# A change to a kernel

A Trainium2 kernel in raw Bass. Each change is traced through the code before it is run; then its result is given, and at the end why.

## The inputs

From the reference program:

~~~python
D_MODEL = 1024
BATCH = 1
SEQ = 512
DEPTH = 2
GRID_W = 64
CTX_LEN = 256
HEAD_DIM = 64
A_HEADS = 8
A_KV_HEADS = 2
A_GROUP = A_HEADS // A_KV_HEADS
A_BLOCK = 128
ROPE_THETA = 10000.0
B_HEADS = 8
NA_ROWS = 8
NA_COLS = 16
C_GROUPS = 4
C_GROUP_W = 128
BRANCH_W = 512
N_BRANCH = 3
D_FF = -(-8 * D_MODEL // (3 * 256)) * 256
IN_SIZES = (A_HEADS * HEAD_DIM, A_KV_HEADS * HEAD_DIM, A_KV_HEADS * HEAD_DIM,
            B_HEADS * HEAD_DIM, B_HEADS * HEAD_DIM, B_HEADS * HEAD_DIM,
            C_GROUPS * C_GROUP_W, N_BRANCH * D_MODEL)
IN_SPLITS = tuple(sum(IN_SIZES[:i + 1]) for i in range(len(IN_SIZES) - 1))
D_IN = sum(IN_SIZES)
DEEPNORM_ALPHA = (2.0 * DEPTH) ** 0.25
DEEPNORM_BETA = (8.0 * DEPTH) ** -0.25
LN_EPS = 1e-6
RMS_EPS = 1e-6
kernel_name = 'hybrid_gqa_natten_fnet_dit_block'
_drawn_inputs = setup_inputs
def setup_inputs(seed: int = 0) -> dict:
    key = jax.random.key(seed)
    ks = jax.random.split(key, 18)
    def nrm(k, shape, s):
        return jax.random.normal(k, shape, jnp.float32) * s
    D = D_MODEL
    return {
        'x': nrm(ks[0], (BATCH, SEQ, D), 1.0),
        'c': nrm(ks[1], (BATCH, D), 1.0),
        'ctx': nrm(ks[2], (BATCH, CTX_LEN, D), 1.0),
        'c_ctx': nrm(ks[3], (D,), 1.0),
        'w_ada': nrm(ks[4], (DEPTH, D, 6 * D), 0.5 * D ** -0.5),
        'b_ada': nrm(ks[5], (DEPTH, 6 * D), 0.02),
        'w_in': nrm(ks[6], (DEPTH, D, D_IN), D ** -0.5),
        'q_norm': 1.0 + nrm(ks[7], (DEPTH, HEAD_DIM), 0.02),
        'k_norm': 1.0 + nrm(ks[8], (DEPTH, HEAD_DIM), 0.02),
        'rpb': nrm(ks[9], (DEPTH, B_HEADS, 2 * NA_ROWS - 1, 2 * NA_COLS - 1), 0.2),
        'w_branch': nrm(ks[10], (DEPTH, N_BRANCH, BRANCH_W, D), BRANCH_W ** -0.5),
        'w_out': nrm(ks[11], (DEPTH, D, D), D ** -0.5 * DEEPNORM_BETA),
        'ln1_g': 1.0 + nrm(ks[12], (DEPTH, D), 0.02),
        'ln1_b': nrm(ks[13], (DEPTH, D), 0.02),
        'w_gu': nrm(ks[14], (DEPTH, D, 2 * D_FF), D ** -0.5),
        'w_down': nrm(ks[15], (DEPTH, D_FF, D), D_FF ** -0.5 * DEEPNORM_BETA),
        'ln2_g': 1.0 + nrm(ks[16], (DEPTH, D), 0.02),
        'ln2_b': nrm(ks[17], (DEPTH, D), 0.02),
    }
def setup_inputs(seed=0):
    import zlib
    import numpy as np
    out = dict(_drawn_inputs(seed))
    spreads = {}
    factors = {'ctx': 7.433,
     'c_ctx': 3.058,
     'b_ada': 5.739,
     'q_norm': 27.648,
     'k_norm': 26.454,
     'rpb': 24.152}
    for name, (base, spread) in spreads.items():
        noise = np.random.default_rng([zlib.crc32(name.encode()), seed]).standard_normal(out[name].shape)
        drawn = base * np.exp(spread * noise) if base else spread * noise
        out[name] = __import__('jax').numpy.asarray(drawn.astype(out[name].dtype))
    for name, factor in factors.items():
        out[name] = (out[name] * factor).astype(out[name].dtype)
    return out
~~~

## The kernel

This version passes the check below. Parts that the changes do not touch are left out, as marked.

~~~python
import concourse.bass as bass
from concourse import mybir
import math
import numpy as np
F32 = mybir.dt.float32
F32R = mybir.dt.float32r
I32 = mybir.dt.int32
ALU = mybir.AluOpType
ACT = mybir.ActivationFunctionType
AX = mybir.AxisListType
DEPTH = 2
D = 1024
LAT, CTX = 512, 256
P = 128
KD = D // P
LT, CT = LAT // P, CTX // P
ALLT = LT + CT
TOK = LAT + CTX
HALF = TOK // 2
HD = 64
HEADS = 8
KV_A = 2
GRID_W, ROWS, WIN = 64, 8, 16
# ... lines 24 to 30 left out
LEAD = 4
ALPHA = (2.0 * DEPTH) ** 0.25
EPS = 1e-6
QSCALE = HD ** -0.5
MASKED = -1e30
# ... lines 36 to 40 left out
ADA_UNITS = 6 * D // P
# ... lines 42 to 44 left out
FILL_STEPS = 3 * KD
BIAS_HALF = BIAS_W // 2
SCORES_AT = ((0, 1024), (0, 768))
# ... lines 48 to 54 stand in the diff
PRIME = 8
ADA_WINDOWS = {("fourier_in", 0): (18, 42), ("values", 0): (42, 48)}
ADA_BESIDE = {("gate_up", 0): (48, 4), ("down", 0): (60, 4), ("gate_up", 1): (72, 3), ("down", 1): (81, 4),
              ("gate_up", 2): (93, 1)}
ADA_PER_PAIR = 6
ADA_FIRST = 18
# ... lines 61 to 67 stand in the diff
class Phase:
    def __init__(self, kind, layer, tiles, unit, units, part=None):
        self.kind, self.layer, self.tiles, self.unit, self.units, self.part = kind, layer, tiles, unit, units, part
        self.width = tiles * P
        self.first, self.chunks = 0, 0
        self.groups = ()
        self.at = {}
def plan():
    phases, unit = [], 0
    def add(kind, layer, tiles, units=0, part=None):
# ... lines 78 to 83 left out
    def add_part(name, layer, part, lead=0):
        first, chunks = PARTS[part]
# ... lines 86 to 110 left out
    for ph in phases:
        ph.at = dict(counts)
# ... lines 113 to 119 left out
def stays(ph, g, i):
    return ph.kind == "bridge" and i >= len(ph.groups[g]) - 2
# ... lines 122 to 126 left out
    return (ph.layer, 0, 0) if ph.kind == "modulate" else (ph.layer, 1, 3) if ph.part == 0 else (ph.layer + 1, 0, 0)
def ends(ph):
    return ph.layer == DEPTH - 1 and ph.part == 1
# ... lines 130 to 143 stand in the diff
            odd = sum(len(tiles) // 2 for tiles in ph.groups)
            got.update({"normed": t - odd, "normed_odd": odd, "turned": n * KD, "h_val": n * KD,
                        "h_hi": n * KD // 2, "h_hi_odd": n * KD // 2, "h_lo": n * KD})
        if ph.part == 0:
            lead = n * LEAD
            got.update({"projected": n * KD, "silu": lead, "hidden": lead, "hidden_hi": lead, "hidden_lo": lead})
        else:
            got["summed"] = n * KD
            if not last:
                got["evacuated"] = KB
# ... lines 154 to 179 left out
def build(nc, x_in, ctx_in, cond, cond_cols, w_first, w_ada, b_ada, stream, qk_gain, norm_rows, bias, ident_in,
          rope_in, dft_ch, dft_lat, dft_ctx, scratch, cond_scratch, out):
    phases, n_units = plan()
    base = (nc.sbuf_base + 63) // 64 * 64
    end = nc.sbuf_top
# ... lines 185 to 196 left out
    h_hi = sb("h_hi", [P, KD, TOK], F32R)
    h_lo = sb("h_lo", [P, KD, TOK], F32R)
# ... lines 199 to 205 left out
    neg_mean = sb("neg_mean", [P, 2, ALLT])
    square_s = sb("square_s", [P, 2, ALLT])
    NH_A = HEADS + KV_A
    var_s = sb("var_s", [P, ALLT * NH_A])
    std_s = sb("std_s", [P, ALLT * NH_A])
    inv_s = sb("inv_s", [P, ALLT * NH_A])
    tmp_s = sb("tmp_s", [P, ALLT * NH_A])
    shift_s = sb("shift_s", [P, ALLT])
# ... lines 214 to 220 left out
    R = cursor[0]
# ... lines 222 to 262 left out
    silu_g = sb("silu_g", [P, 2, TOK], at=R)
# ... lines 264 to 271 left out
    ps = nc.alloc_psum_tensor("ps", [P, 8, 512], F32)
# ... lines 273 to 291 left out
    def S(name):
        if name not in sems:
            sems[name] = nc.alloc_semaphore(name)
        return sems[name]
# ... lines 296 to 299 left out
    def after(ph, n=1):
# ... lines 301 to 303 left out
    def at(ph, name):
        return ph.at.get(name, 0) + (PRIME if name in PRIMED else 0)
# ... lines 306 to 315 left out
    with block:
# ... lines 317 to 450 left out
        def _(act):
# ... lines 452 to 457 left out
            nc.scalar.activation(cond_rows[:, :], cond_rows[:, :], ACT.Silu).then_inc(S("cond_ready"), 1)
# ... lines 459 to 478 left out
            def row_tile(ph, g, i, second):
                t = ph.groups[g][i]
                return span(ROWS_BANK[i % 2], D) if not second and stays(ph, g, i) else xr[:, t, :]
            def squares(ph, g, second, some=slice(None)):
                tiles, of = ph.groups[g], xn_first if ph.kind == "first_norm" else xn
                base = (2 - ends(ph)) * len(ph.groups[0]) * g + second * len(tiles) * (ph.kind == "bridge")
                for i, t in list(enumerate(tiles))[some]:
                    act.wait_ge(S("mean_ready"), at(ph, "mean_ready") + base + i + 1)
                    if second and ph.kind == "bridge":
                        act.wait_ge(S("shifted"), at(ph, "shifted") + len(ph.groups[0]) * g + i + 1)
                    nc.scalar.activation(of[:, slot_of(ph, g, i), :], row_tile(ph, g, i, second), ACT.Square, bias=neg_mean[:, second, t:t + 1],
# ... lines 490 to 499 stand in the diff
            def store(ph, g):
                for i, t in enumerate(ph.groups[g]):
                    act.wait_ge(S("shifted"), at(ph, "shifted") + len(ph.groups[0]) * g + i + 1)
                    dst = out[t, :, :] if ends(ph) else scratch[2 * ph.layer + ph.part + 1, t, :, :]
                    act.dma_start(dst, xr[:, t, :]).then_inc(S("stored"), 16)
            def modulated(ph, g, k):
                layer, part, m = modulated_into(ph)
                a, b = columns_of(ph.groups[g])
                if k == 0:
                    act.wait_ge(S("mods_ready"), MODS_READY[layer, part])
                act.wait_ge(S("turned"), at(ph, "turned") + KD * g + k + 1)
                for x, y, c in by_condition(a, b):
                    some = turned_columns(ph, k, x - a, y - a)
                    last = nc.scalar.activation(some, some, ACT.Identity,
                                                scale=mods_v[:, layer, m + 1, k, c:c + 1],
                                                bias=mods_v[:, layer, m, k, c:c + 1])
                last.then_inc(S("h_val"), 1)
                if k % 2:
                    act.wait_ge(S("h_val"), at(ph, "h_val") + KD * g + k + 1)
                    nc.scalar.activation(h_hi[:, k, a:b], turned_columns(ph, k, 0, b - a), ACT.Copy).then_inc(S("h_hi_odd"), 1)
            def rows_of_input(t):
                return x_in[t * P:(t + 1) * P, :] if t < LT else ctx_in[(t - LT) * P:(t - LT + 1) * P, :]
            def first_norm(ph):
                for t in range(ALLT):
                    if t == ALLT // 2:
                        act.wait_ge(S("first_used"), 1)
                    act.dma_start(xr[:, t, :], rows_of_input(t)).then_inc(S("loaded"), 16)
# ... lines 527 to 555 left out
            def tokens_a(ph):
                bridge = after(ph, -1) if ph.layer else None
                banks, u = token_banks(ph), ph.unit
# ... lines 559 to 588 left out
            def query_parts(ph, c):
                w = ph.width
                for x in range(2):
                    rows = slice(HD * x, HD * x + HD)
                    last = nc.scalar.activation(halves(q_st[1][c][x][rows, 0:w], w), product(qk_bank(c, 0), w, rows), ACT.Copy,
                                                scale=QSCALE)
# ... lines 595 to 779 left out
            def bridge(ph):
                lead = ph.part == 0
                def projected(g, k):
                    a, b = columns_of(ph.groups[g])
                    bank = (KD * g + k) % PRODUCT_BANKS
                    for x, y, c in by_condition(a, b):
                        last = nc.scalar.activation(acc[:, k, x:y], ps[:, bank, x - a:y - a], ACT.Copy,
                                                    scale=mods_v[:, ph.layer, 2, k, c:c + 1])
                    last.then_inc(S("projected"), 1)
                def produced(g, k):
                    u = ph.unit + KD * g + k
                    act.wait_ge(S("unit_done"), u + 1)
                    if u + 2 < n_units:
                        split(u + 2, k % 2)
                    if lead:
                        projected(g, k)
                def gated(g, c):
# ... lines 797 to 803 stand in the diff
                        unit_done(u, n % 2, (lambda: gated(g, n // 2)) if n % 2 == 0 else None)
                        return
# ... lines 806 to 811 stand in the diff
                for k in range(KD):
                    produced(0, k)
                if lead:
# ... lines 815 to 855 stand in the diff
                    for n in range(KB):
                        consumed(0, n)
                        if n == 0:
                            squares(ph, 1, 0)
                        elif n == 2:
                            squares(ph, 1, 1)
                    applied(ph, 1)
                    store(ph, 1)
                if ends(ph):
                    act.wait_ge(S("stored"), at(ph, "stored") + 16 * ph.tiles)
            def gate_up(ph):
                with act.Fori(0, ph.chunks // 2) as i:
                    for c in range(2):
                        def use():
                            act.wait_ge(S("hidden"), at(ph, "hidden") + 2 * i + c - 1)
                            nc.scalar.activation(halves(silu_g[:, c, 0:ph.width], ph.width), product(chunk_bank(ph, c), ph.width), ACT.Silu
                                                 ).then_inc(S("silu"), 1)
# ... lines 873 to 883 left out
        def _(dve):
            prime(dve, ("branch_read", "merged", "hidden", "summed", "added", "ada_used"))
            def ada_three(kind, n):
                for s in range(ADA_SLOTS):
                    dve.wait_ge(ada_ready[s], 16 * (n - ADA_FIRST // ADA_SLOTS) + 16)
                    u = ADA_SLOTS * n + s
                    for c, done in enumerate(("ada_half", "ada_used")):
# ... lines 891 to 894 left out
                        nc.vector.scalar_tensor_tensor(
                            ada_unused[kind][:, :], ada_raw[kind][:, s, :], 1.0, ada_cond[kind][:, c, :],
                            ALU.mult, ALU.mult, accum_out=mods[:, bass.ds(u, 1), c]).then_inc(S(done), 1)
# ... lines 898 to 901 left out
            def ada_window(kind, layer):
                first, end = ADA_WINDOWS[kind, layer]
                n = list(ADA_WINDOWS).index((kind, layer)) + 1
                dve.wait_ge(S("cond_loaded"), 32 + 16 * n)
                with dve.Fori(first // ADA_SLOTS, end // ADA_SLOTS) as i:
                    ada_three(kind, i)
                dve.wait_ge(S("ada_used"), PRIME - ADA_FIRST + end)
                ada_biased(first, end, mods[:, first:end, :])
# ... lines 910 to 954 stand in the diff
                def tile_mean(i):
                    dve.wait_ge(S("added"), at(ph, "added") + base + i + 1)
                    mean(ph, 0, tiles[i])
                for i, t in enumerate(tiles):
                    dve.wait_ge(S("rows_turned"), at(ph, "rows_turned") + base + i + 1)
                    rows = span(ROWS_BANK[i % 2], D)
                    nc.vector.scalar_tensor_tensor(rows if stays(ph, g, i) else xr[:, t, :], xr[:, t, :], ALPHA, rows, ALU.mult, ALU.add,
                                                   accum_out=sum_s[:, 0, t:t + 1]).then_inc(S("added"), 1)
# ... lines 963 to 974 stand in the diff
                def shift(i):
                    t = tiles[i]
                    dve.wait_ge(S("scaled"), at(ph, "scaled") + base + i + 1)
                    scaled = span(ROWS_BANK[i % 2], D) if stays(ph, g, i) else xn[:, slot_of(ph, g, i), :]
                    nc.vector.scalar_tensor_tensor(xr[:, t, :], scaled, inv_s[:, t:t + 1],
                                                   ln_rows[:, 1, :], ALU.mult, ALU.add,
                                                   accum_out=sum_s[:, 1, t:t + 1]).then_inc(S("shifted"), 1)
                def tile_mean(i):
# ... lines 983 to 1001 stand in the diff
                    t = tiles[i]
                    nc.vector.tensor_scalar(of[:, slot_of(ph, g, i), :], xr[:, t, :], inv_s[:, ALLT + t:ALLT + t + 1],
                                            shift_s[:, t:t + 1], ALU.mult, ALU.add).then_inc(S("normed_odd"), 1)
            def parts_of_h(ph, g):
                a, b = columns_of(ph.groups[g])
                def low(k):
                    nc.vector.tensor_tensor(h_lo[:, k, a:b], turned_columns(ph, k, 0, b - a), h_hi[:, k, a:b].bitcast(F32), ALU.subtract
                                            ).then_inc(S("h_lo"), 1)
                for k in range(0, KD, 2):
                    n = (KD * g + k) // 2 + 1
                    dve.wait_ge(S("h_val"), at(ph, "h_val") + KD * g + k + 1)
                    nc.vector.tensor_copy(h_hi[:, k, a:b], turned_columns(ph, k, 0, b - a)).then_inc(S("h_hi"), 1)
                    dve.wait_ge(S("h_hi"), at(ph, "h_hi") + n)
# ... lines 1015 to 1017 left out
            def first_norm(ph):
                dve.wait_ge(S("loaded"), 16 * ALLT)
                for t in range(ALLT):
                    nc.vector.tensor_reduce(sum_s[:, 1, t:t + 1], xr[:, t, :], axis=AX.X, op=ALU.add
                                            ).then_inc(S("summed_x"), 1)
# ... lines 1023 to 1029 stand in the diff
                for s in (1, 4):
                    nc.vector.tensor_scalar(bias_v[:, :, s, :], bias_v[:, :, s, :], 1.0, None, ALU.add
                                            ).then_inc(S("bias_raised"), 1)
                dve.wait_ge(S("bias_raised"), 2)
# ... lines 1034 to 1041 left out
            def tokens_a(ph):
# ... lines 1043 to 1045 left out
                step = chain("rope_step", at(ph, "rope_step"))
# ... lines 1047 to 1064 left out
            def rotate(ph):
                step = chain("rope_step", at(ph, "rope_step") - ROTATE_STEPS)
# ... lines 1067 to 1073 left out
                for t in range(ALLT):
# ... lines 1075 to 1082 left out
                    for a, b, g in parts:
                        for quarter in range(2):
                            def of(v, q):
                                return v.rearrange("p h (a q d) -> p h a q d", a=2, q=2)[:, :, :, q, :]
# ... lines 1087 to 1281 left out
            def chunk_of_hidden(ph, n, c, count, a, b, bank, wide):
                w = b - a
                hi = hid_hi[:, bass.ds(n, 1), a:b].rearrange("p a b -> p (a b)")
                lo = hid_lo[:, bass.ds(n, 1), a:b].rearrange("p a b -> p (a b)")
                up = product(bank, w) if wide else ps[:, bank, 0:w]
                def shaped(x):
                    return halves(x, w) if wide else x
                dve.wait_ge(S("silu"), at(ph, "silu") + count + 1)
                nc.vector.tensor_tensor(up, shaped(silu_g[:, c, 0:w]), up, ALU.mult).then_inc(S("hidden"), 1)
                dve.wait_ge(S("hidden"), at(ph, "hidden") + count + 1)
                nc.vector.tensor_copy(shaped(hi), up).then_inc(S("hidden_hi"), 1)
                dve.wait_ge(S("hidden_hi"), at(ph, "hidden_hi") + count + 1)
                nc.vector.tensor_tensor(shaped(lo), up, shaped(hi.bitcast(F32)), ALU.subtract).then_inc(S("hidden_lo"), 1)
# ... lines 1295 to 1301 left out
            def bridge(ph):
                lead = ph.part == 0
                def produced(g, k):
                    a, b = columns_of(ph.groups[g])
                    bank = (KD * g + k) % PRODUCT_BANKS
                    dve.wait_ge(S("unit_done"), ph.unit + KD * g + k + 1)
                    summed(ph, k, [(acc[:, k, x:y], ps[:, bank, x - a:y - a], mods_v[:, ph.layer, 5, k, c:c + 1])
                                   for x, y, c in by_condition(a, b)])
# ... lines 1310 to 1327 stand in the diff
                    consumed(0, 3)
                    for c in range(LEAD):
                        consumed(1, c)
                    return
                for k in range(KD):
# ... lines 1333 to 1354 stand in the diff
                beside = ada_beside(ph)
                if beside and beside[0] == ADA_UNITS:
                    dve.wait_ge(S("cond_loaded"), 32 + 16 * (len(ADA_WINDOWS) + 1))
                def pair(i, ada):
                    for c in range(2):
                        n = 2 * i + c
                        if ada and ph.first:
                            ada_three("gate_up", beside[0] // ADA_SLOTS + n)
                        elif ada and c:
# ... lines 1364 to 1366 left out
                loaded = beside[1] // (2 if ph.first else 1) if beside else 0
                for i in range(loaded):
                    pair(i, True)
                if (ph.kind, ph.part) == list(ADA_BESIDE)[-1] and beside:
                    end = DEPTH * ADA_UNITS
                    dve.wait_ge(S("ada_used"), PRIME + end - ADA_FIRST)
# ... lines 1373 to 1377 left out
            def down(ph):
                beside, w = ada_beside(ph), ph.width
# ... lines 1380 to 1393 left out
            for ph in phases:
                if (ph.kind, ph.layer) in ADA_WINDOWS and ph.kind != "values":
                    ada_window(ph.kind, ph.layer)
                work = {"first_norm": first_norm, "modulate": modulate, "tokens_a": tokens_a, "values": values,
# ... lines 1398 to 1403 left out
        def _(pe):
# ... lines 1405 to 1438 left out
            def group_columns(u, s, bank, x_hi, x_lo, k_tiles, a, b, ready=lambda k: None, between=lambda k: None):
                for k in range(k_tiles):
                    weights_ready(u, k * P)
                    ready(k)
                    for name in TERMS:
                        w, x = term(name, s, x_hi, x_lo)
                        last = nc.tensor.matmul(ps[:, bank, 0:b - a], w[:, s, k * P:(k + 1) * P], x[:, k, a:b],
                                                start=k == 0 and name == TERMS[0], stop=k == k_tiles - 1 and name == TERMS[-1])
                    between(k)
                return last
# ... lines 1449 to 1461 left out
            def h_ready(ph, g):
                def ready(k):
                    pe.wait_ge(S("h_lo"), at(ph, "h_lo") + KD * g + k + 1)
                return ready
            def turn_columns(ph, g):
                def between(k):
# ... lines 1468 to 1478 left out
            def turn_rows(ph, g):
                chunks, base = ("projected", "summed")[ph.part], len(ph.groups[0]) * g
# ... lines 1481 to 1490 left out
            def fourier_in(ph):
                pe.wait_ge(S("h_lo"), at(ph, "h_lo") - 3)
                ready = h_ready(after(ph, -1), 0)
                for j in range(KB):
                    columns(ph, ph.unit + j, j % 2, fixed(2 * j, True), h_hi, h_lo, KD, ready=ready).then_inc(S("unit_done"), 1)
            def token_rows(u, s, tiles, cols, banks, kk_first, per, free, between=lambda k: None):
                for kk in range(per):
                    k = kk_first + kk
                    weights_ready(u, kk * cols)
                    for t in range(tiles):
# ... lines 1501 to 1508 left out
                        between(kk * tiles + t)
                last.then_inc(S("unit_done"), 1)
            def tokens_a(ph):
                banks, u, first = token_banks(ph), ph.unit, 0
                for units, tiles, cols in ((4, ph.tiles, 512), (2, ALLT, 256)):
                    def free(t):
                        n = first + t
                        if banks[n] in banks[:n]:
                            held = max(m for m in range(n) if banks[m] == banks[n])
# ... lines 1518 to 1523 stand in the diff
                    if ph.layer and cols == 256:
                        for k in range(KD):
                            h_ready(after(ph, -1), 1)(k)
                    for j in range(units):
                        between = turn_columns(after(ph, -1), 1) if ph.layer and cols == 512 and j == 1 else lambda k: None
                        token_rows(u + j, j % 2, tiles, cols, banks[first:], j * per, per, free, between)
                    u += units
                    first += tiles
            def values(ph):
                pe.wait_ge(S("branch_read"), at(ph, "branch_read") - 3)
                columns(ph, ph.unit, 0, fixed(qk_bank(0, 1), True), h_hi, h_lo, KD, width=TOK).then_inc(S("unit_done"), 1)
                pe.wait_ge(S("branch_read"), at(ph, "branch_read") - 2)
                columns(ph, ph.unit + 1, 1, fixed(qk_bank(0, 0), ph.width > LAT), h_hi, h_lo, KD).then_inc(S("unit_done"), 1)
# ... lines 1537 to 1583 left out
            def o_ready(ph):
                def ready(k):
# ... lines 1586 to 1592 left out
            def merge_a(ph):
                for c in range(KD):
# ... lines 1595 to 1599 left out
                    last = columns(ph, u, u % 2, fixed(bank, ph.width > LAT), o_sb[:, :, 0, :], o_sb[:, :, 1, :], KB, first=KB * (c % 2),
                                   ready=o_ready(ph))
# ... lines 1602 to 1766 left out
            def bridge(ph):
                lead = ph.part == 0
                made = ("projected", "summed")[ph.part]
                x_hi, x_lo, k_tiles = (y_hi, y_lo, KD) if lead else (hid_hi, hid_lo, PARTS[-1][1])
                def ready(k):
# ... lines 1772 to 1774 left out
                        pe.wait_ge(S("hidden_lo"), at(ph, "hidden_lo") - k_tiles + k + 1)
                def produced(g, n, between=lambda k: None):
                    a, b = columns_of(ph.groups[g])
                    m = KD * g + n
                    if m >= PRODUCT_BANKS:
                        pe.wait_ge(S(made), at(ph, made) + m - PRODUCT_BANKS + 1)
                    group_columns(ph.unit + m, n % 2, m % PRODUCT_BANKS, x_hi, x_lo, k_tiles, a, b, ready, between
                                  ).then_inc(S("unit_done"), 1)
# ... lines 1783 to 1790 left out
                if ends(ph):
                    pe.wait_ge(S("shifted"), at(ph, "shifted") + len(ph.groups[0]))
# ... lines 1793 to 1795 left out
                if not lead:
                    for n in range(KB):
                        m = 2 * KD + n
                        if n < PRODUCT_BANKS:
                            pe.wait_ge(S("summed"), at(ph, "summed") + m - PRODUCT_BANKS + 1)
                        else:
                            pe.wait_ge(S("evacuated"), at(ph, "evacuated") + n - PRODUCT_BANKS + 1)
                        group_columns(first + n, n % 2, m % PRODUCT_BANKS, h_hi, h_lo, KD, 0, LAT,
                                      h_ready(ph, 0) if n == 0 else lambda k: None).then_inc(S("unit_done"), 1)
                        if n == 0:
                            turn_rows(ph, 1)
                    return
                for g, tiles in enumerate(ph.groups):
# ... lines 1809 to 1828 stand in the diff
                pe.wait_ge(S("summed"), at(ph, "summed") - 1)
                with pe.Fori(0, ph.chunks // 2) as i:
                    for c in range(2):
                        u, bank, wide = ph.unit + 4 * i + 2 * c, chunk_bank(ph, c), ph.width > LAT
                        pe.wait_ge(S("silu"), at(ph, "silu") + 2 * i + c - 1)
                        if c and ph.first:
                            pe.wait_ge(S("hidden_lo"), at(ph, "hidden_lo"))
                        columns(ph, u, 0, fixed(bank, wide), h_hi, h_lo, KD).then_inc(S("unit_done"), 1)
                        pe.wait_ge(S("summed"), at(ph, "summed"))
                        pe.wait_ge(S("hidden_lo"), at(ph, "hidden_lo") + 2 * i + c - 1)
                        columns(ph, u + 1, 1, fixed(bank + 2, wide), h_hi, h_lo, KD).then_inc(S("unit_done"), 1)
            def down(ph):
                chunks = PARTS[ph.part][1]
                def ready(k):
                    pe.wait_ge(S("hidden_lo"), at(ph, "hidden_lo") - chunks + k + 1)
                with pe.Fori(0, KD // 2) as i:
                    for s in range(2):
                        pe.wait_ge(S("summed"), at(ph, "summed") + 2 * i + s - 1)
                        columns(ph, ph.unit + 2 * i + s, s, fixed(2 * s, ph.width > LAT), hid_hi, hid_lo, chunks,
                                ready=ready).then_inc(S("unit_done"), 1)
            for ph in phases:
                work = {"first_norm": first_norm, "modulate": modulate, "fourier_in": fourier_in, "tokens_a": tokens_a,
                        "fourier": fourier, "merge_c": merge_c, "merge_a": merge_a, "merge_b": merge_b, "values": values,
                        "attention": attention, "bridge": bridge, "gate_up": gate_up, "down": down}.get(ph.kind)
                if work:
                    work(ph)
TOKEN_BANKS = ((0, 1, 2, 3, 4, 5, 6, 7), (2, 0, 1, 3, 4, 5, 6, 7))
MODS_READY = {(0, 0): 1, (0, 1): 2, (1, 0): 4, (1, 1): 4}
def token_banks(ph):
# ... lines 1858 to 1863 stand in the diff
    return TOKEN_BANKS[ph.layer][(n + ph.tiles + ALLT) % 8]
def latent_keys(branch, t):
    if t >= LT:
# ... lines 1867 to 1896 left out
    for c, first in ((1, 2 * pairs - 3), (2, 4 * pairs - 3), (3, 4 * pairs)):
# ... lines 1898 to 1920 left out
    tiles = [row * GRID_W + block * WIN + col for block in range(GRID_W // WIN)]
    for block in (2, 3):
        tiles[block] = np.where(col == 0, tiles[block], LAT - tiles[3 - block])
    return np.concatenate(tiles)
def context_order():
    first = np.arange(P)
# ... lines 1927 to 1963 left out
        for n, (first, count) in enumerate(PARTS):
# ... lines 1965 to 2042 left out
    got = np.empty((1, LAT, D), np.float32)
    got[0, latent_order()] = r.results[0]["out_x"].reshape(LAT, D)
    return got
~~~

## The check

Each version is built for the chip and then run in the instruction-level simulator with its race detector on. The run must end, and the outputs must be finite and agree with the reference within bounds. A version can fail by a data race, a semaphore race, a deadlock, NaN or inf, wrong values, a read of memory that it has not written, or a refusal by the build. The simulator fills memory that was never written with NaN and refuses most reads of bytes that still belong to an earlier tile. The race detector takes semaphore waits and drains, with what follows from them, as order. Queue order serves between TensorE's matmuls and transposes, except in the row-tile case below; on another engine it does not order a compute instruction's write after an earlier compute instruction's read, whatever the distance. It also counts as data races, when nothing orders them, two engines on one PSUM bank and 32-partition quadrant, reads included; two matmuls from different row tiles of one tiling mode into one bank and quadrant; and two Pool instructions in which different Q7 cores both read or both write the same 16 partitions, the cores being counted from each operand's start partition. A wait on an engine's compute instruction covers its earlier compute instructions. Most reads of SBUF or PSUM bytes last written under another tensor's name are refused, padding included.

## Change 1, to the kernel above

~~~diff
--- before.py
+++ after.py
@@ -48,7 +48,6 @@
 TURN_BANK, OUT_BANK, FILL_BANK = (4, 3), (6, 5), (7, 6)
 TURNED_BANK, ROWS_BANK = (4, 5, 6, 7), (4, 6)
 PRODUCT_BANKS = 3
-LEAD_BANKS = ((3, 1), (2, 0))
 MERGE_BANKS = (2, 0, 4, 6)
 VALUE_BANKS = (4, 5, 6, 7, 2, 3)
 VALUE_ORDER = (2, 3, 4, 5, 0, 1)
@@ -61,7 +60,8 @@
 GROUPS = {(0, 0): ((0, 1, 2), (3, 4, 5)), (0, 1): ((0, 1, 2, 3), (4, 5)),
           (1, 0): ((0, 1), (2, 3)), (1, 1): ((0, 1), (2, 3))}
 ALL_TILES = (tuple(range(ALLT)),)
-FIRST_ROOT, SECOND_ROOT = 9, 10
+FIRST_ROOT, SECOND_ROOT = 14, 16
+ROOT_BANK = 3
 ROTATE_STEPS = 11 + 3 * ALLT
 ROPE_STEPS = ROTATE_STEPS + 3 + 2 * ALLT
 ROOT_SEED = float(0x5F3759DF)
@@ -130,14 +130,14 @@
 def increments(ph):
     t, k = ph.tiles, ph.kind
     if k == "first_norm":
-        return {"loaded": 16 * t, "summed_x": t, "mean_ready": t, "squared": t, "norm_step": SECOND_ROOT * t, "root_ready": t,
+        return {"loaded": 16 * t, "summed_x": t, "mean_ready": t, "squared": t, "norm_step": 12, "root_ready": 1,
                 "normed": t // 2, "normed_odd": t // 2}
     if k == "modulate":
         return {"turned": KD, "h_val": KD, "h_hi": KD // 2, "h_hi_odd": KD // 2, "h_lo": KD}
     if k == "bridge":
         last, n = ends(ph), len(ph.groups)
         got = {"rows_turned": t, "added": t, "mean_ready": (2 - last) * t, "squared": (2 - last) * t,
-               "norm_step": t * (FIRST_ROOT + SECOND_ROOT * (not last)), "root_ready": t * (2 - last),
+               "norm_step": n * (FIRST_ROOT + SECOND_ROOT * (not last)), "root_ready": n * (2 - last),
                "scaled": t, "shifted": t, "stored": 16 * t, "rows_loaded": 32,
                "x_loaded0": 16 * len(ph.groups[0]), "x_loaded1": 16 * len(ph.groups[1])}
         if not last:
@@ -490,10 +490,9 @@
                                          accum_out=square_s[:, second, t:t + 1]).then_inc(S("squared"), 1)
             def applied(ph, g):
                 tiles, of = ph.groups[g], xn_first if ph.kind == "first_norm" else xn
-                ready = at(ph, "root_ready") + (2 * len(ph.groups[0]) * g + len(tiles) if ph.kind == "bridge" else 0)
+                act.wait_ge(S("root_ready"), at(ph, "root_ready") + (2 * g + 2 if ph.kind == "bridge" else 1))
                 for i in range(0, len(tiles), 2):
                     t = tiles[i]
-                    act.wait_ge(S("root_ready"), ready + i + 1)
                     nc.scalar.activation(of[:, slot_of(ph, g, i), :], xr[:, t, :], ACT.Identity,
                                          scale=inv_s[:, ALLT + t:ALLT + t + 1],
                                          bias=shift_s[:, t:t + 1]).then_inc(S("normed"), 1)
@@ -797,7 +796,7 @@
                     w = P * len(ph.groups[g])
                     n = LEAD * g + c
                     act.wait_ge(S("hidden"), at(ph, "hidden") + n - 1)
-                    nc.scalar.activation(silu_g[:, c % 2, 0:w], ps[:, LEAD_BANKS[c % 2][0], 0:w], ACT.Silu).then_inc(S("silu"), 1)
+                    nc.scalar.activation(silu_g[:, c % 2, 0:w], ps[:, lead_bank(g, 2 * c), 0:w], ACT.Silu).then_inc(S("silu"), 1)
                 def consumed(g, n):
                     u = ph.unit + 2 * KD + 2 * LEAD * g + n
                     if lead:
@@ -806,6 +805,21 @@
                     def use():
                         nc.scalar.activation(u_cols[:, n, 0:LAT], ps[:, (2 * KD + n) % PRODUCT_BANKS, :], ACT.Copy).then_inc(S("evacuated"), 1)
                     unit_done(u, n % 2, use)
+                def norm_work(g, n):
+                    tiles = len(ph.groups[g])
+                    steps = {4: ((4, 0, 1), (5, 1, 2), (6, 2, 4)), 3: ((2, 0, 1), (3, 1, 3)),
+                             2: ((3, 0, 1), (4, 1, 2)) if g and lead else ((3, 0, 2),)}[tiles]
+                    if n == 0:
+                        squares(ph, g, 0)
+                    for step, first, end in steps:
+                        if n == step:
+                            squares(ph, g, 1, slice(first, end))
+                    if n == (6 if tiles > 3 else 5):
+                        applied(ph, g)
+                    if n == 6:
+                        store(ph, g)
+                        for j in range(KD):
+                            modulated(ph, g, j)
                 if lead:
                     act.wait_ge(S("merged"), at(ph, "merged"))
                     act.wait_ge(S("mods_ready"), MODS_READY[ph.layer, 1])
@@ -815,41 +829,20 @@
                     load_table(ACT.Silu)
                 for k in range(KD):
                     produced(1, k)
-                    if k == 0:
-                        squares(ph, 0, 0)
-                    elif ends(ph):
-                        if k == KD - 3:
+                    if ends(ph):
+                        if k == 0:
+                            squares(ph, 0, 0)
+                        elif k == KD - 3:
                             store(ph, 0)
-                    elif k == 2 and len(ph.groups[0]) > 2:
-                        squares(ph, 0, 1, slice(0, 1))
-                    elif k == 3:
-                        squares(ph, 0, 1, slice(len(ph.groups[0]) > 2, None))
-                    elif k == 4:
-                        applied(ph, 0)
-                    elif k == 5:
-                        store(ph, 0)
-                    elif k == KD - 2:
-                        for j in range(KD):
-                            modulated(ph, 0, j)
+                    else:
+                        norm_work(0, k)
                 if ends(ph):
                     squares(ph, 1, 0)
                     store(ph, 1)
                 elif lead:
                     for n in range(2 * LEAD):
                         consumed(0, n)
-                        if n == 0:
-                            squares(ph, 1, 0)
-                        elif n == 2 and len(ph.groups[1]) > 2:
-                            squares(ph, 1, 1, slice(0, 1))
-                        elif n == 3:
-                            squares(ph, 1, 1, slice(len(ph.groups[1]) > 2, None))
-                        elif n == 4:
-                            applied(ph, 1)
-                        elif n == 5:
-                            store(ph, 1)
-                        elif n == 6:
-                            for j in range(KD):
-                                modulated(ph, 1, j)
+                        norm_work(1, n)
                     for n in range(2 * LEAD):
                         consumed(1, n)
                 else:
@@ -910,45 +903,36 @@
                 dve.wait_ge(S("mods_ready"), n + 1)
             def chain(name, start):
                 count = [start]
-                def step(instruction):
-                    count[0] += 1
-                    instruction.then_inc(S(name), 1)
+                def step(*instructions):
+                    for instruction in instructions:
+                        count[0] += 1
+                        instruction.then_inc(S(name), 1)
                     dve.wait_ge(S(name), count[0])
                 return step
             def mean(ph, second, t):
                 nc.vector.tensor_scalar(neg_mean[:, second, t:t + 1], sum_s[:, second, t:t + 1], -1.0 / D, None,
                                         ALU.mult).then_inc(S("mean_ready"), 1)
-            def inverse_root(ph, g, second, i):
+            def roots(ph, g, second):
                 tiles, last = ph.groups[g], ends(ph)
-                n, t, before = len(tiles), tiles[i], len(ph.groups[0]) * g
-                if ph.kind == "bridge":
-                    count = (2 - last) * before + n * second + i
-                    steps = (FIRST_ROOT + SECOND_ROOT * (not last)) * before
-                    steps += FIRST_ROOT * n + SECOND_ROOT * i if second else FIRST_ROOT * i
-                else:
-                    count, steps = i, SECOND_ROOT * i
-                step = chain("norm_step", at(ph, "norm_step") + steps)
+                n, t = len(tiles), tiles[0]
+                step = chain("norm_step", at(ph, "norm_step") + (FIRST_ROOT + SECOND_ROOT * (not last)) * g + FIRST_ROOT * second)
                 a = ALLT * second + t
-                var, root, tmp, inv = (x[:, a:a + 1] for x in (var_s, std_s, tmp_s, inv_s))
-                total = square_s[:, second, t:t + 1]
-                dve.wait_ge(S("squared"), at(ph, "squared") + count + 1)
-                step(nc.vector.tensor_scalar(var, total, D * EPS, None, ALU.add))
-                step(nc.vector.tensor_scalar(tmp.bitcast(I32), var.bitcast(I32), 1, None, ALU.logical_shift_right))
-                step(nc.vector.tensor_scalar(root.bitcast(I32), tmp.bitcast(I32), -1.0, ROOT_SEED, ALU.mult, ALU.add))
-                scale = 1.0
+                tmp, root = tmp_s[:, a:a + n], inv_s[:, a:a + n]
+                var_p, tmp_p, root_p = (ps[:, ROOT_BANK, 8 * x:8 * x + n] for x in range(3))
+                dve.wait_ge(S("squared"), at(ph, "squared") + (2 - last) * len(ph.groups[0]) * g + n * second + n)
+                step(nc.vector.tensor_scalar(var_p, square_s[:, second, t:t + n], 1.0 / D, EPS, ALU.mult, ALU.add))
+                step(nc.vector.tensor_scalar(tmp_p.bitcast(I32), var_p.bitcast(I32), 1, None, ALU.logical_shift_right))
+                step(*(nc.vector.tensor_scalar(x.bitcast(I32), tmp_p.bitcast(I32), -1.0, ROOT_SEED, ALU.mult, ALU.add) for x in (root, root_p)))
                 for turn in range(3):
-                    step(nc.vector.tensor_scalar(tmp, root, root, var, ALU.mult, ALU.mult))
-                    step(nc.vector.tensor_scalar(root, tmp, -3.0 * scale * scale, root, ALU.add, ALU.mult))
-                    scale = -2.0 * scale ** 3
-                got = nc.vector.tensor_scalar(inv, root, math.sqrt(D) / scale, None, ALU.mult)
+                    step(nc.vector.scalar_tensor_tensor(tmp, root, -0.5, root_p, ALU.mult, ALU.mult))
+                    step(nc.vector.tensor_tensor(tmp, tmp, var_p, ALU.mult))
+                    got = nc.vector.scalar_tensor_tensor(root, tmp, 1.5, root_p, ALU.add, ALU.mult)
+                    if turn < 2 or second:
+                        step(got, nc.vector.scalar_tensor_tensor(root_p, tmp, 1.5, root_p, ALU.add, ALU.mult))
                 if second:
-                    step(got)
-                    got = nc.vector.tensor_scalar(shift_s[:, t:t + 1], neg_mean[:, 1, t:t + 1], inv, None, ALU.mult)
+                    got = nc.vector.tensor_tensor(shift_s[:, t:t + n], neg_mean[:, 1, t:t + n], root_p, ALU.mult)
                 got.then_inc(S("root_ready"), 1)
-                dve.wait_ge(S("root_ready"), at(ph, "root_ready") + count + 1)
-            def second_roots(ph, g):
-                for i in range(len(ph.groups[g])):
-                    inverse_root(ph, g, 1, i)
+                dve.wait_ge(S("root_ready"), at(ph, "root_ready") + (2 - last) * g + second + 1)
             def added(ph, g):
                 tiles, base = ph.groups[g], len(ph.groups[0]) * g
                 dve.wait_ge(S(f"x_loaded{g}"), at(ph, f"x_loaded{g}") + 16 * len(tiles))
@@ -963,12 +947,17 @@
                     if i:
                         tile_mean(i - 1)
                 tile_mean(len(tiles) - 1)
-            def affine(ph, g, between=()):
+            def affine(ph, g, works={}):
                 tiles, base = ph.groups[g], len(ph.groups[0]) * g
+                n = len(tiles)
                 dve.wait_ge(S("rows_loaded"), at(ph, "rows_loaded") + 32)
+                def then(point):
+                    for work in works.get(point, ()):
+                        work()
                 def scale(i):
                     t = tiles[i]
                     rows, kept = span(ROWS_BANK[i % 2], D), stays(ph, g, i)
+                    dve.wait_ge(S("squared"), at(ph, "squared") + (2 - ends(ph)) * base + i + 1)
                     nc.vector.scalar_tensor_tensor(rows if kept else xn[:, slot_of(ph, g, i), :], rows if kept else xr[:, t, :],
                                                    neg_mean[:, 0, t:t + 1], ln_rows[:, 0, :], ALU.add, ALU.mult
                                                    ).then_inc(S("scaled"), 1)
@@ -983,19 +972,21 @@
                     dve.wait_ge(S("shifted"), at(ph, "shifted") + base + i + 1)
                     if not ends(ph):
                         mean(ph, 1, tiles[i])
-                inverse_root(ph, g, 0, 0)
-                scale(0)
-                for i in range(1, len(tiles)):
-                    inverse_root(ph, g, 0, i)
+                for i in range(n - 1):
                     scale(i)
-                    shift(i - 1)
+                    then(("scaled", i))
+                roots(ph, g, 0)
+                then("rooted")
+                shift(0)
+                scale(n - 1)
+                tile_mean(0)
+                then(("shifted", 0))
+                for i in range(1, n):
+                    shift(i)
                     if i > 1:
-                        tile_mean(i - 2)
-                    for work in between[i - 1:i]:
-                        work()
-                shift(len(tiles) - 1)
-                for i in range(max(0, len(tiles) - 2), len(tiles)):
-                    tile_mean(i)
+                        tile_mean(i - 1)
+                    then(("shifted", i))
+                tile_mean(n - 1)
             def applied(ph, g):
                 tiles, of = ph.groups[g], xn_first if ph.kind == "first_norm" else xn
                 for i in range(1, len(tiles), 2):
@@ -1023,7 +1014,18 @@
                 for t in range(ALLT):
                     dve.wait_ge(S("summed_x"), at(ph, "summed_x") + t + 1)
                     mean(ph, 1, t)
-                second_roots(ph, 0)
+                step = chain("norm_step", at(ph, "norm_step"))
+                var, tmp, inv = (x[:, ALLT:2 * ALLT] for x in (var_s, tmp_s, inv_s))
+                dve.wait_ge(S("squared"), at(ph, "squared") + ALLT)
+                step(nc.vector.tensor_scalar(var, square_s[:, 1, :], 1.0 / D, EPS, ALU.mult, ALU.add))
+                step(nc.vector.tensor_scalar(tmp.bitcast(I32), var.bitcast(I32), 1, None, ALU.logical_shift_right))
+                step(nc.vector.tensor_scalar(inv.bitcast(I32), tmp.bitcast(I32), -1.0, ROOT_SEED, ALU.mult, ALU.add))
+                for turn in range(3):
+                    step(nc.vector.scalar_tensor_tensor(tmp, inv, -0.5, inv, ALU.mult, ALU.mult))
+                    step(nc.vector.tensor_tensor(tmp, tmp, var, ALU.mult))
+                    step(nc.vector.scalar_tensor_tensor(inv, tmp, 1.5, inv, ALU.add, ALU.mult))
+                nc.vector.tensor_tensor(shift_s[:, :], neg_mean[:, 1, :], inv, ALU.mult).then_inc(S("root_ready"), 1)
+                dve.wait_ge(S("root_ready"), at(ph, "root_ready") + 1)
                 applied(ph, 0)
                 dve.wait_ge(S("consts"), 16 * 4)
                 bias_v = ada_bias[:, :].rearrange("p (l s k) -> p l s k", l=DEPTH, s=6)
@@ -1310,18 +1312,19 @@
                 def consumed(g, c):
                     a, b = columns_of(ph.groups[g])
                     dve.wait_ge(S("unit_done"), ph.unit + 2 * KD + 2 * LEAD * g + 2 * c + 2)
-                    chunk_of_hidden(ph, c, c % 2, LEAD * g + c, a, b, LEAD_BANKS[c % 2][1], False)
+                    chunk_of_hidden(ph, c, c % 2, LEAD * g + c, a, b, lead_bank(g, 2 * c + 1), False)
+                def works(of, g, points):
+                    return {point: [lambda k=k: of(g, k) for k in some] for point, some in points.items()}
                 if lead:
                     added(ph, 0)
                     affine(ph, 0)
-                    second_roots(ph, 0)
+                    roots(ph, 0, 1)
                     applied(ph, 0)
                     parts_of_h(ph, 0)
                     added(ph, 1)
-                    consumed(0, 0)
-                    affine(ph, 1)
+                    affine(ph, 1, works(consumed, 0, {"rooted": (0,)}))
                     consumed(0, 1)
-                    second_roots(ph, 1)
+                    roots(ph, 1, 1)
                     applied(ph, 1)
                     consumed(0, 2)
                     parts_of_h(ph, 1)
@@ -1333,22 +1336,20 @@
                     produced(0, k)
                 produced(1, 0)
                 added(ph, 0)
-                produced(1, 1)
-                beside = len(ph.groups[0]) - 1
-                affine(ph, 0, [lambda k=k: produced(1, k) for k in range(2, 2 + beside)])
-                for k in range(2 + beside, KD - 2):
-                    produced(1, k)
+                if len(ph.groups[0]) > 2:
+                    affine(ph, 0, works(produced, 1, {("scaled", 0): (1,), ("scaled", 2): (2,), "rooted": (3, 4), ("shifted", 0): (5,),
+                                                      ("shifted", 3): (6,)}))
+                else:
+                    affine(ph, 0, works(produced, 1, {"rooted": (1, 2), ("shifted", 0): (3,), ("shifted", 1): (4, 5, 6)}))
                 if not ends(ph):
-                    second_roots(ph, 0)
+                    roots(ph, 0, 1)
                     applied(ph, 0)
-                produced(1, KD - 2)
-                if not ends(ph):
                     parts_of_h(ph, 0)
                 produced(1, KD - 1)
                 added(ph, 1)
                 affine(ph, 1)
                 if not ends(ph):
-                    second_roots(ph, 1)
+                    roots(ph, 1, 1)
                     applied(ph, 1)
             def gate_up(ph):
                 w = ph.width
@@ -1518,6 +1519,8 @@
                             pe.wait_ge(S("evacuated"), at(ph, "evacuated") + held + 1)
                         elif not ph.layer:
                             pe.wait_ge(S("evacuated"), at(ph, "evacuated") - KB + banks[n] // 2 + 1)
+                        elif banks[n] == ROOT_BANK:
+                            pe.wait_ge(S("root_ready"), at(ph, "root_ready"))
                         elif n < PRODUCT_BANKS:
                             pe.wait_ge(S("evacuated"), at(ph, "evacuated") - KB + n + 2)
                     per = UNIT * P // cols
@@ -1809,20 +1812,19 @@
                     a, b = columns_of(tiles)
                     for c in range(LEAD):
                         u, n = first + 2 * LEAD * g + 2 * c, LEAD * g + c
-                        gate_bank, up_bank = LEAD_BANKS[c % 2]
-                        if n == 1:
-                            pe.wait_ge(S("projected"), at(ph, "projected") + 2 * KD - 1)
-                        elif n > 1:
-                            pe.wait_ge(S("silu"), at(ph, "silu") + n - 1)
-                        group_columns(u, 0, gate_bank, h_hi, h_lo, KD, a, b, h_ready(ph, g) if c == 0 else lambda k: None
+                        if n < 2:
+                            pe.wait_ge(S("projected"), at(ph, "projected") + 2 * KD - 2 + 2 * n)
+                        else:
+                            pe.wait_ge(S("hidden_lo"), at(ph, "hidden_lo") + n - 1)
+                        group_columns(u, 0, lead_bank(g, 2 * c), h_hi, h_lo, KD, a, b, h_ready(ph, g) if c == 0 else lambda k: None
                                       ).then_inc(S("unit_done"), 1)
                         if n == 0:
                             turn_rows(ph, 1)
-                        if n < 2:
-                            pe.wait_ge(S("projected"), at(ph, "projected") + 2 * KD - 2 * (n == 0))
+                        if n == 0:
+                            pe.wait_ge(S("projected"), at(ph, "projected") + 2 * KD - 1)
                         else:
-                            pe.wait_ge(S("hidden_lo"), at(ph, "hidden_lo") + n - 1)
-                        group_columns(u + 1, 1, up_bank, h_hi, h_lo, KD, a, b,
+                            pe.wait_ge(S("silu"), at(ph, "silu") + n)
+                        group_columns(u + 1, 1, lead_bank(g, 2 * c + 1), h_hi, h_lo, KD, a, b,
                                       between=turn_columns(ph, 1) if g == 0 and c == LEAD - 1 else lambda k: None
                                       ).then_inc(S("unit_done"), 1)
             def gate_up(ph):
@@ -1858,6 +1860,8 @@
     return [TOKEN_BANKS[ph.layer][n % 8] for n in range(ph.tiles + ALLT)]
 def chunk_bank(ph, c):
     return 4 * ((c + (ph.first > 0)) % 2)
+def lead_bank(g, n):
+    return (2 * KD + 2 * LEAD * g + n) % PRODUCT_BANKS
 def qk_bank(c, key):
     return (0, 2)[key] if c == 0 else 6
 def z_bank(ph, n):
~~~

### Trace

1. The hunks in order.
   - `LEAD_BANKS` goes. `FIRST_ROOT, SECOND_ROOT = 14, 16`; `ROOT_BANK = 3`.
   - `increments`: `norm_step` and `root_ready` are counted per group; `first_norm` gives 12 and 1.
   - ACT `applied`: one wait on `root_ready`.
   - ACT `gated`: the bank comes from `lead_bank`. `norm_work` replaces the inline schedules.
   - DVE: `step` takes several instructions; `roots` works a whole group, partly in PSUM bank 3 (`var_p`, `tmp_p`, `root_p`).
   - DVE `affine`: the scales of all tiles but the last run before the root, and each scale waits on `squared`; work is hung on named points.
   - DVE `first_norm`: a root over all six tiles in SBUF.
   - DVE `bridge`: new interleaving of `produced` and `consumed`.
   - PE `tokens_a`: a `root_ready` wait for bank 3. PE lead: new banks and waits. `lead_bank` is defined.

2. Counters. A first root makes steps of 1, 1 and 2 increments, then turns 0 and 1 with 1+1+2 each, and turn 2 with 1+1, its `got` going to `root_ready`: 4+8+2 = 14. A second root has 4+12 = 16. `first_norm` has 3+9 = 12. All three match the constants. The `root_ready` waits in `roots` are `(2 - last)*g + second + 1`, so 1, 2, 3, 4 for a bridge that does not end; ACT waits for 2g+2, which is 2 and 4. The counts agree.

3. Lead banks. `lead_bank(g, n)` is (16 + 8g + n) % 3. Chunk 0 has its gate in bank 1, last used by product 13, and waits for `projected` 14. Its up is in bank 2, used by product 14, and waits for 15. The gate of chunk 1 is in bank 0, used by product 15, and waits for 16. Its up is in bank 1, read by the silu of chunk 0, and waits for `silu` 1. The gate of chunk 2 is in bank 2 and waits for `hidden_lo` 1, the up of chunk 0. The gate of chunk 4 is in bank 24 % 3 = 0, held by the up of chunk 2, and waits for `hidden_lo` 3. The last chunk, 7, has its gate in bank 0 and its up in bank 1: banks 30 % 3 and 31 % 3. Its waits are `hidden_lo` 6 for the up of chunk 5 (27 % 3 = 0) and `silu` 7 for the gate of chunk 6 (28 % 3 = 1). Each bank is free by its wait.

4. Can the lead schedule lock up? In layer 0, group 1, ACT takes gate 0 and squares three tiles. DVE has passed `added(ph, 1)`, scales tiles 0 and 1, roots, and only then runs `consumed(0, 0)`, which needs up 0 and silu 1; PE can supply up 0 without DVE's hidden work. At n = 2 and 3 ACT squares for the second mean, and DVE's shifts wait for nothing from ACT. `consumed(0, 1)` needs silu 2, issued at n = 2 before the squares. `roots(ph, 1, 1)` then meets ACT's n = 3 squares, and ACT's `applied` at n = 5 follows. No cycle shows.

5. Does `applied` at k = 6 for the four-tile group lock up? It follows the finish of product unit 14, so PE must turn group 0 only in unit 15. That call is among left-out lines. The earlier DVE code ran `produced(1, KD - 2)` before `parts_of_h(ph, 0)`, and four turned banks for eight columns need those parts, which points to unit 15. DVE's `produced(1, 6)` precedes `tile_mean(3)`; unit 14 needs only `summed` through product 11, made after the root, and its weight split comes at ACT's k = 4. That split is not behind tile 3. No deadlock follows from the printed lines.

6. `affine` hazards. `scale(i)` may overwrite rows or the xn slot that ACT's square uses. The added wait `(2 - ends(ph)) * base + i + 1` covers that square. `shift(i)` waits for `scaled`, and `inv_s` is ready because `roots` ends on its own `root_ready` wait. These orders hold.

7. Bank 3 against other engines. The lead products and chunks now stay in banks 0 to 2, rows use 4 to 7. Layer 1's tokens wait for all `root_ready`. In `gate_up` with `ph.first`, c = 1 takes banks among 0 to 3 after `hidden_lo` at its full count, and the DVE roots precede the last of those increments. No cross-engine clash shows on the printed lines.

8. Operand legality. Each root instruction has at most one PSUM tensor input, as the Trainium skill's PSUM page requires: `root` and `tmp` are SBUF, `root_p` and `var_p` are PSUM. Writes to PSUM are F32 or I32, four bytes. `8*x:8*x+n` with n ≤ 4 keeps the three regions apart. Every region is written before it is read: `var_p`, then `tmp_p`, then `root_p`.

9. The arithmetic: y(1.5 − 0.5·v·y²) is formed as tmp = −0.5·y·y, tmp·v, (tmp+1.5)·y, with v = total/D + EPS. `inv_s` and `root_p` receive the same value, so results would be right if ordered.

10. Is each step inside `roots` ordered? The first pair writes `root` and `root_p`, both only reading `tmp_p`: no overlap. The pair in a turn is different. `got = nc.vector.scalar_tensor_tensor(root, tmp, 1.5, root_p, ...)` reads `root_p`. Then `step(got, nc.vector.scalar_tensor_tensor(root_p, tmp, 1.5, root_p, ...))` issues an instruction that writes `root_p`. Python evaluates the second instruction before `step` runs, and `step` emits its only `dve.wait_ge` after both. Between the read of bank 3, columns 16 to 16+n, by `got` and the write of the same bytes there is no wait or drain.

11. Could queue order close it? Both are VectorE. The check states that on an engine other than TensorE, queue order does not order a write after an earlier read at any distance. The increment on `got` is consumed only by the wait behind the pair. With n = 3 in layer 0, `root_p` is ps[:, 3, 16:19], read by the first and written by the second, in turns 0 and 1 of every first root. The single-root `first_norm` waits after each instruction, so it is clean. The suspicion stands.

12. Weighing. The counters, banks and schedules hold where printed. The unordered read and write of `root_p` occur on every schedule, first in the layer 0 lead bridge, before any output is compared. The forecast is a data race there.

Verdict before the run: it fails with a data race (chance of passing: 8 in 100).

### Result

The version passed the check. It also gave the right result on a Trainium2 chip.

## Why change 1 passed

A near version deadlocked:

~~~text
DeadlockException: Deadlock detected!
simulate(): machine quiescent with 29 timeline(s) still parked — deadlock:
  core 0 I-18819: parked on SemWait { wait: SyncWait { sync_type: semaphore, id: 113, ant_name: Some("lo_made"), wait_mode: sem_ge_imm, wait_value: Some(313), wait_reg: None }, receive_overhead_ns: 12 }
  core 0 I-2510: parked on SemWait { wait: SyncWait { sync_type: semaphore, id: 125, ant_name: Some("hi_made"), wait_mode: sem_ge_imm, wait_value: Some(313), wait_reg: None }, receive_overhead_ns: 35 }
[cut]
~~~

From that version to this one:

~~~diff
--- before.py
+++ after.py
@@ -808,15 +808,14 @@
                 def norm_work(g, n):
                     tiles = len(ph.groups[g])
+                    steps = {4: ((4, 0, 1), (5, 1, 2), (6, 2, 4)), 3: ((2, 0, 1), (3, 1, 3)),
+                             2: ((3, 0, 1), (4, 1, 2)) if g and lead else ((3, 0, 2),)}[tiles]
                     if n == 0:
                         squares(ph, g, 0)
-                    elif n == 2 and tiles > 2:
-                        squares(ph, g, 1, slice(0, 1))
-                    elif n == 3:
-                        squares(ph, g, 1, slice(1, tiles) if tiles > 2 else slice(0, 1 if g and lead else tiles))
-                    elif n == 4 and tiles == 2 and g and lead:
-                        squares(ph, g, 1, slice(1, 2))
-                    elif n == 5:
+                    for step, first, end in steps:
+                        if n == step:
+                            squares(ph, g, 1, slice(first, end))
+                    if n == (6 if tiles > 3 else 5):
                         applied(ph, g)
-                    elif n == 6:
+                    if n == 6:
                         store(ph, g)
                         for j in range(KD):
@@ -1340,5 +1339,5 @@
                 if len(ph.groups[0]) > 2:
                     affine(ph, 0, works(produced, 1, {("scaled", 0): (1,), ("scaled", 2): (2,), "rooted": (3, 4), ("shifted", 0): (5,),
-                                                      ("shifted", 2): (6,)}))
+                                                      ("shifted", 3): (6,)}))
                 else:
                     affine(ph, 0, works(produced, 1, {"rooted": (1, 2), ("shifted", 0): (3,), ("shifted", 1): (4, 5, 6)}))
~~~

The easiest place to break is the four-tile group of layer 0, `(0, 1): ((0, 1, 2, 3), (4, 5))`. ACT must prepare weights for the products that DVE waits for while DVE is still normalising.

ACT's `produced` calls `split(u + 2, k % 2)`, so product k = 6 depends on ACT reaching k = 4. DVE calls `produced(1, 6)` before `tile_mean(3)`. ACT's second squares of tile 3 wait for that mean.

The near version issued those squares at n = 3, as `slice(1, tiles)`. ACT then waits for tile 2's mean, which DVE gives in that version only after `produced(1, 6)` at `("shifted", 2)` (tile 3's comes later still), DVE for `unit_done` of product 6, and PE for a split that ACT makes only at k = 4. The parked waits on `lo_made` and `hi_made` at 313 fit this; that they belong to this product is likely, since the message does not name it.

`4: ((4, 0, 1), (5, 1, 2), (6, 2, 4))` moves tiles 2 and 3 to k = 6, after the split of k = 4. The squares of tile 0 at k = 4 and tile 1 at k = 5 need only products up to 4 and 5. The move of `produced(1, 6)` to `("shifted", 3)` would not have cured it alone, as `tile_mean(3)` still follows it (not run).

The rule, from the code: no ACT wait may come before a split on which its own signal depends.

The trace in hindsight. Steps 11 and 12 drew the wrong conclusion from a true reading in step 10. They took `step(got, nc.vector.scalar_tensor_tensor(root_p, tmp, 1.5, root_p, ALU.add, ALU.mult))` as an unordered write after `got` read `root_p`. There is indeed no wait between them, and the stated check says queue order does not serve there, but the run reported no race. The statement and the result disagree, and nothing printed says why. One feature was not weighed: the writer itself reads the same bytes on the same engine behind `got`. Whether that exempts it is unproven. The Trainium skill's VectorE page says a following op that is not held may start earlier and warns of stale same-engine reads after writes; it reports no failure of this write-after-read form. The chip result was right.

Step 5 set out to check `applied` at k = 6 and rightly noted that the split at ACT's k = 4 is not behind tile 3. It did not walk the second squares at k = 4, 5 and 6 one by one, the real risk. Its placing of the column turn in unit 15 was inference from left-out lines.

To carry over. When squares or other waiting work moves inside a loop that also splits weights two units ahead, check for each group size that the awaited signal does not need a split issued later by the same engine.
